# A change to a kernel

A Trainium2 kernel in raw Bass. Each change is traced through the code before it is run; then its result is given, and at the end why.

## The inputs

From the reference program:

~~~python
D_MODEL = 1024
BATCH = 1
SEQ = 1024
DEPTH = 2
DEC_BATCH = 8
DEC_SEQ = 1
PAST_LEN = 256
PAGE_SIZE = 128
HA = 4
DA = 128
WA = HA * DA
HB = 4
DKB = 64
DVB = 64
WB = HB * DVB
DC = 256
CONV_W = 31
D_FF = 2816
FFN_CONV_W = 3
Q_BLOCK = 128
RET_CHUNK = 128
ROPE_BASE = 10000.0
EPS = 1e-6
COL_SIZES = (WA, WA, WA, HA, HB * DKB, HB * DKB, WB, WB, DC, DC)
N_IN = sum(COL_SIZES)
kernel_name = 'hybrid_fox_retnet_conformer_decoder_step'
F32 = jnp.float32
_drawn_inputs = setup_inputs
def setup_inputs(seed: int = 0) -> dict:
    key = jax.random.key(seed)
    ks = jax.random.split(key, 32)
    n_pages = PAST_LEN // PAGE_SIZE
    n_used = DEC_BATCH * n_pages
    n_pool = n_used + (n_used + 3) // 4
    perm = jax.random.permutation(ks[0], n_pool)
    page_table = perm[:n_used].reshape(DEC_BATCH, n_pages).astype(jnp.int32)
    def nrm(k, shape, s):
        return jax.random.normal(k, shape, F32) * s
    return {
        'x_prompt': nrm(ks[1], (BATCH, SEQ, D_MODEL), 1.0),
        'x_sample': nrm(ks[2], (DEC_BATCH, DEC_SEQ, D_MODEL), 1.0),
        'cache_k': nrm(ks[3], (DEPTH, n_pool, PAGE_SIZE, HA, DA), 1.0),
        'cache_v': nrm(ks[4], (DEPTH, n_pool, PAGE_SIZE, HA, DA), 1.0),
        'cache_logf': jax.nn.log_sigmoid(4.0 + nrm(ks[5], (DEPTH, n_pool, PAGE_SIZE, HA), 1.0)),
        'state_ret': nrm(ks[6], (DEPTH, DEC_BATCH, HB, DKB, DVB), 0.5),
        'state_conv': nrm(ks[7], (DEPTH, DEC_BATCH, CONV_W - 1, DC), 1.0),
        'state_ffn_conv': nrm(ks[8], (DEPTH, DEC_BATCH, FFN_CONV_W - 1, 2 * D_FF), 1.0),
        'page_table': page_table,
        'c_prompt': nrm(ks[9], (BATCH, D_MODEL), 1.0),
        'c_sample': nrm(ks[10], (DEC_BATCH, D_MODEL), 1.0),
        'ada_w': nrm(ks[11], (DEPTH, D_MODEL, 6 * D_MODEL), 0.5 * D_MODEL ** -0.5),
        'ada_b': nrm(ks[12], (DEPTH, 6 * D_MODEL), 0.02),
        'norms': 1.0 + nrm(ks[13], (DEPTH, 4, D_MODEL), 0.1),
        'w_in': nrm(ks[14], (DEPTH, D_MODEL, N_IN), D_MODEL ** -0.5),
        'b_f': 4.0 + nrm(ks[15], (DEPTH, HA), 0.5),
        'ret_gn_g': 1.0 + nrm(ks[16], (DEPTH, WB), 0.1),
        'conv_w': nrm(ks[17], (DEPTH, CONV_W, DC), CONV_W ** -0.5),
        'conv_b': nrm(ks[18], (DEPTH, DC), 0.02),
        'conv_ln_g': 1.0 + nrm(ks[19], (DEPTH, DC), 0.1),
        'conv_ln_b': nrm(ks[20], (DEPTH, DC), 0.02),
        'w_o': nrm(ks[21], (DEPTH, D_MODEL, D_MODEL), D_MODEL ** -0.5),
        'ffn_up': nrm(ks[22], (DEPTH, D_MODEL, 2 * D_FF), D_MODEL ** -0.5),
        'ffn_conv_w': nrm(ks[23], (DEPTH, FFN_CONV_W, 2 * D_FF), FFN_CONV_W ** -0.5),
        'ffn_conv_b': nrm(ks[24], (DEPTH, 2 * D_FF), 0.02),
        'ffn_down': nrm(ks[25], (DEPTH, D_FF, D_MODEL), D_FF ** -0.5),
    }
def setup_inputs(seed=0):
    import zlib
    import numpy as np
    out = dict(_drawn_inputs(seed))
    spreads = {}
    factors = {'cache_logf': 3.351, 'conv_b': 4.886, 'conv_ln_b': 8.0, 'ffn_conv_b': 5.34}
    for name, (base, spread) in spreads.items():
        noise = np.random.default_rng([zlib.crc32(name.encode()), seed]).standard_normal(out[name].shape)
        drawn = base * np.exp(spread * noise) if base else spread * noise
        out[name] = __import__('jax').numpy.asarray(drawn.astype(out[name].dtype))
    for name, factor in factors.items():
        out[name] = (out[name] * factor).astype(out[name].dtype)
    return out
~~~

## The kernel

This version passes the check below. Parts that the changes do not touch are left out, as marked.

~~~python
from contextlib import ExitStack
import numpy as np
import concourse.bass as bass
from concourse import mybir
F32 = mybir.dt.float32
F32R = mybir.dt.float32r
BF16 = mybir.dt.bfloat16
I32 = mybir.dt.int32
ALU = mybir.AluOpType
ACT = mybir.ActivationFunctionType
AX_X = mybir.AxisListType.X
P = 128
D_MODEL, TP, S, DEPTH = 1024, 1024, 8, 2
NT = TP + S
KD = D_MODEL // P
HA, DA, HB, DB, DC = 4, 128, 4, 64, 256
# ... lines 17 to 19 left out
FT = D_FF // P
PAST, PAGE = 256, 128
NPG = PAST // PAGE
EPS = 1e-6
NC8 = TP // P
TC = NC8 + 1
# ... lines 26 to 29 left out
A_SCALE = DA ** -0.5
# ... lines 31 to 35 left out
HALVES = ((0, 512), (512, 1024))
# ... lines 37 to 47 left out
        at, n = CONST[name]
# ... lines 49 to 67 left out
    half = DB // 2
# ... lines 69 to 82 left out
        self.e, self.sem, self.n = e, sem, 0
# ... lines 84 to 105 left out
    last = None
# ... lines 107 to 120 left out
def const(k, name):
    at, n = CONST[name]
    return k.consts[:, at:at + n]
def bc(ap, axis, n):
    shape = list(ap.shape)
    shape.insert(axis, n)
    return ap.unsqueeze(axis).to_broadcast(shape)
def block_entry(k):
    nc, d = k.nc, k.dram
    with ExitStack() as ctx:
        sb = lambda n, s, t=F32: ctx.enter_context(nc.sbuf_tensor(k.tag + n, s, t))
        ps = lambda n, s, t=F32: ctx.enter_context(nc.psum_tensor(k.tag + n, s, t))
        sem = lambda n: ctx.enter_context(nc.semaphore(n))
# ... lines 134 to 138 left out
        loaded, const_loaded, turned, moved, csilu, cturned, zeroed = (
# ... lines 140 to 157 left out
            dve.tensor_copy(k.ident_bf[:, :], const(k, "ident"))
# ... lines 159 to 173 left out
        def _(pe):
            ident = const(k, "ident")
# ... lines 176 to 194 left out
V_ADA, V_NORM, V_CB, V_LG, V_LB, V_GN = 0, 48, 80, 82, 84, 86
def block_modulation(k, L):
# ... lines 197 to 201 left out
    with ExitStack() as ctx:
        sb = lambda n, s, t=F32: ctx.enter_context(nc.sbuf_tensor(k.tag + n, s, t))
# ... lines 204 to 207 left out
        sq = [sb(f"msq{i}", [P, NT]) for i in range(3)]
# ... lines 209 to 215 left out
        (product_done, row_ready, turned, added, c_ready, rows_loaded, rows_turned, scaled, summed, sums_ready, link_v) = (
            k.sem(n) for n in ("product_done", "row_ready", "turned", "added", "c_ready", "rows_loaded", "rows_turned", "scaled",
                               "summed", "sums_ready", "link_v"))
# ... lines 219 to 222 left out
        row = lambda a: a.rearrange("(r p) -> r p", p=P)
# ... lines 224 to 238 left out
        def _(pe):
            def turn(b):
# ... lines 241 to 322 left out
        last = pe.matmul(st[0:w, c:c + 1], tile[:, c * P:c * P + w], const(k, "ones")[:, 0:1],
                         start=(first and c == 0), stop=final, skip_group_check=True)
# ... lines 325 to 333 left out
    return dve.tensor_tensor(diag[:, :, :], bc(const(k, "ident"), 1, TC), bc(k.inv[:, :], 2, P), ALU.mult)
# ... lines 335 to 337 left out
        last = pe.matmul(rb[:, OFF + a:OFF + b], const(k, "ones"), flat[:, a:b], start=True, stop=True)
    return last
POOL_LOWS = (0, 2, 4, 6)
class Normed:
# ... lines 342 to 360 left out
    def on_act(self, act):
# ... lines 362 to 364 left out
        for kk in range(KD):
            act.wait_ge(self.h_scaled, kk + 1)
            ht, hi, bias = self.h[kk % 3], k.h_hi[:, kk, 0:TP], k.mod[:, self.shift, kk, 0:1]
# ... lines 368 to 403 left out
def block_project(k, L):
    nc, d = k.nc, k.dram
    tiles = [COL_CA + DC, COL_CA, COL_CA + DC + P, COL_CA + P] + [COL_BQ + P * j for j in range(6)]
    with ExitStack() as ctx:
        sb = lambda n, s, t=F32: ctx.enter_context(nc.sbuf_tensor(k.tag + n, s, t))
# ... lines 409 to 422 left out
        normed = Normed(k, slot[0], [u[:, 0, 0:TP], u[:, 1, 0:TP], swap[:, 0:TP]], hs, 0, 1)
        diag_ready, rb_ready = k.sem("diag_ready"), k.sem("rb_ready")
# ... lines 425 to 500 left out
        def _(pe):
            ident = const(k, "ident")
# ... lines 503 to 560 left out
        def _(act):
# ... lines 562 to 569 left out
            for i in range(nt):
# ... lines 571 to 597 left out
                elif 4 <= i < 8:
# ... lines 599 to 605 left out
                    for quad in range(4):
                        src = 32 * (quad ^ 1)
# ... lines 608 to 615 left out
        def _(dve):
# ... lines 617 to 666 left out
            for part, row, plus in ((2, 1, 0.0), (4, 2, 1.0), (5, 3, 0.0)):
                mod_gain(k, dve, part, row, plus).then_inc(k.quiet, 1)
PASS = ((0, 344), (344, 688), (688, NT))
NORM_COLS = ((0, 384), (384, 768), (768, NT))
N_TILES = 3 * HA + 2
N_PASS = 3 * N_TILES
ROW_AT = (0, 1, 0, 3, 0, 0, 0, 0)
ST = 400
def block_mixer(k, L):
    nc, d = k.nc, k.dram
    with ExitStack() as ctx:
        sb = lambda n, s, t=F32: ctx.enter_context(nc.sbuf_tensor(k.tag + n, s, t))
        ps = lambda n, s: ctx.enter_context(nc.psum_tensor(k.tag + n, s, F32))
        arena = k.x[:, :, :].rearrange("p a b -> p (a b)")
        q, kf = ([arena[:, NT * (2 * n + i):NT * (2 * n + i) + NT] for i in range(2)] for n in range(2))
        vf, bias = arena[:, 4 * NT:5 * NT], arena[:, 5 * NT:5 * NT + TP]
        k_tok, prob_t = (arena[:, 5 * NT + TP * n:5 * NT + TP * n + TP] for n in (1, 2))
        v_tok = [sb(f"v_tok{i}", [P, TP]) for i in range(2)]
        prob = [sb(f"prob{i}", [P, TP]) for i in range(2)]
# ... lines 686 to 698 stand in the diff
        gv, gy, gt = (sb(n, [P, TC * (HB + 1)]) for n in ("gv", "gy", "gt"))
        dense = [ps(f"dense{i}", [P, BANK]) for i in range(2)]
# ... lines 701 to 709 stand in the diff
             "state_loaded", "turned", "scored", "kz_done", "kv_moved", "att_done", "qxi_done", "ready", "up_ready",
             "state_done", "moved", "pre_link", "cum_ready", "qk_ready", "vst_ready", "samp_ready", "samp_link", "samp_read",
# ... lines 712 to 718 stand in the diff
        N_POOL = d["cache_k"].shape[1]
        (lf_loaded, e_ready, b_ready, lg_ready, qk_ready2, rows_ready, rows_link, neg_ready, exp_done, prob_ready, pt_ready) = (
            k.sem("p_" + n) for n in ("lf_loaded", "e_ready", "b_ready", "lg_ready", "qk_ready", "rows_ready", "rows_link", "neg_ready",
                                      "exp_done", "prob_ready", "pt_ready"))
        R = S * HA
# ... lines 724 to 730 stand in the diff
        LAST = N_PASS + 4
        def column(n):
            if n >= 3 * HA:
                return COL_BQ + P * (6 + n - 3 * HA)
            return (2 * HA * DA, 0, HA * DA)[n % 3] + DA * (n // 3)
        def phase(p):
            h, at = divmod(p - 9, 9)
            return (h, at) if p >= 9 and h < HA else (HA, p - 9 - 9 * HA) if p >= 9 else (-1, at)
# ... lines 739 to 743 left out
        def _(sp):
            def load(n):
                if n >= 3:
                    sp.wait_ge(lo_done, n - 2)
                src = w_in[:, :, column(n):column(n) + P] if n < N_TILES else w_o[:, :, P * (n - N_TILES):P * (n - N_TILES) + P]
# ... lines 749 to 751 left out
            def load_keys(h):
                if h == 0:
                    sp.wait_ge(tapped, 2 * CONV_W - TAPS_EARLY)
                elif h < 3:
                    sp.wait_ge(prod_done, 2 * h)
                else:
                    sp.wait_ge(scored, NC8 * 3)
                    sp.wait_ge(turned, 9)
                    sp.wait_ge(new_done, 9)
                for n in range(S * NPG):
                    sp.dma_start(pages[h][:, n % NPG, DA * (n // NPG):DA * (n // NPG) + DA],
                                 d["cache_k"][L, bass.ds(page(n), 1), :, h, :].rearrange("o p n -> p (o n)")).then_inc(k_loaded[h % 2], 16)
            def store(h):
                sp.wait_ge(tok_moved, 3 * h + 3)
                for name, src in (("k_prompt", k_tok), ("v_prompt", v_tok[h % 2])):
                    sp.dma_start(d[name][L, 0, :, h, :].rearrange("(c p) n -> p c n", p=P),
                                 src[:, :].rearrange("p (c n) -> p c n", n=P)).then_inc(stored, 16)
                for n, name in enumerate(("k_sample", "v_sample")):
                    sp.dma_start(d[name][L, :, 0, h, :], kv_new[:, n, :]).then_inc(stored, 16)
            load(1)
            for hh in range(2):
                sp.dma_start(s0[:, hh, :, :], d["state_ret"][L, :, 2 * hh:2 * hh + 2].rearrange(
                    "s h d e -> (h d) s e")).then_inc(state_loaded, 16)
            load(2)
# ... lines 776 to 812 left out
        def _(pe):
            ident, ones, pair = (const(k, n) for n in ("ident", "ones", "pair"))
# ... lines 815 to 863 left out
            def back(c):
                b = c % 2
                pe.wait_ge(kv_moved, c + 1)
                pe.wait_ge(att_done, c + 1)
                pe.wait_ge(qxi_done, c + 1)
# ... lines 869 to 875 stand in the diff
                    for hp in range(2):
                        pe.matmul(o_bank[64 * hp:64 * hp + 64, P * hh:P * hh + P], vt[b][:, P * hh + 64 * hp:P * hh + 64 * hp + 64],
# ... lines 878 to 883 left out
                for hh in range(2):
                    for hp in range(2):
                        cols = slice(P * hh + 64 * hp, P * hh + 64 * hp + 64)
                        last = pe.matmul(x_bank[64 * hp:64 * hp + 64, 64 * hh:64 * hh + 64], kz[b][:, cols], vt[b][:, cols],
                                         start=True, stop=True)
                last.then_inc(up_ready, 1)
            def turn_blocks(src):
# ... lines 891 to 905 stand in the diff
                else:
                    pe.wait_ge(p_moved, NC8 * h)
                pe.wait_ge(evac, 9 * h + 3)
                turn_blocks(vf)
            def turn_keys(h):
                pe.wait_ge(tok_moved, 3 * h + 1)
                pe.wait_ge(evac, 9 * h + 9)
                turn_blocks(kf[h % 2])
                if h == 0:
                    pe.wait_ge(r_moved, NC8)
                else:
                    pe.wait_ge(o_moved, NC8 * h)
                for n, src in enumerate((kf[h % 2], vf)):
# ... lines 919 to 926 stand in the diff
                pe.matmul(sc[:, a0 + n - P:a0 + n], k.ident_bf[:, :], k.mask_bf[:, :], start=True, stop=False, skip_group_check=True)
                for a, b in HALVES:
                    if a < n:
                        last = pe.matmul(sc[:, a0 + a:a0 + min(b, n)], q[h % 2][:, P * i:P * i + P], kf[h % 2][:, a:min(b, n)],
                                         start=(b < n), stop=True, skip_group_check=True)
                last.then_inc(scored, 1)
            def turn_probs(h, i):
                pe.wait_ge(normed, NC8 * h + i + 1)
                if i < 2:
                    pe.wait_ge(tok_moved, 3 * h + 2)
                else:
                    pe.wait_ge(p_moved, NC8 * h + (i - 1 if i < 4 else i))
                for c in range(i + 1):
                    to = score_cols(i)[0] + P * c
                    last = pe.transpose(turn[:, to:to + P], prob[i % 2][:, P * c:P * c + P], ident)
                last.then_inc(p_turned, 1)
            def values(h, i):
# ... lines 944 to 956 stand in the diff
                    row = P * (ROW_AT[i] + c)
                    last = pe.matmul(o_bank[:, at:at + P], v_tok[h % 2][:, P * c:P * c + P], prob_t[:, row:row + P],
                                     start=(c == 0), stop=(c == i))
                last.then_inc(o_ready, 1)
            def attention(h, at):
                if at == 0:
# ... lines 963 to 969 stand in the diff
                elif at == 1:
                    scores(h, 0)
                    scores(h, 1)
                    turn_keys(h)
                elif at == 2:
# ... lines 975 to 991 left out
                elif at == 6:
                    values(h, 4)
                    turn_probs(h, 5)
                    scores(h, 7)
# ... lines 996 to 1017 stand in the diff
                if n == 0:
                    pe.wait_ge(state_done, 1 + NC8)
# ... lines 1020 to 1044 left out
            def norm_rows(n):
                pe.wait_ge(g_diag, n + 1)
                a, b = NORM_COLS[n % 3]
                if n < 6:
                    for hp in range(2):
                        last = pe.matmul(x_bank[64 * hp:64 * hp + 64, 0:b - a], ones[:, 0:64], gdiag[hp][:, 0:b - a], start=True,
                                         stop=True)
                else:
                    last = pe.matmul(x_bank[:, 0:b - a], ones, gdiag[n % 2][:, 0:b - a], start=True, stop=True)
# ... lines 1054 to 1060 stand in the diff
                    pe.matmul(out, const(k, "after"), lf[:, :, pg, :], start=True, stop=False)
                    for later in range(pg + 1, NPG):
                        pe.matmul(out, ones, lf[:, :, later, :], start=False, stop=False)
                    last = pe.matmul(out, ones, e_new, start=False, stop=True)
# ... lines 1065 to 1072 left out
            def sample_probs():
# ... lines 1074 to 1076 left out
                pe.matmul(x_bank[:, 2 * R:3 * R], ones[0:R, :], dnew, start=True, stop=True).then_inc(pt_ready, 1)
            for p in range(LAST):
                if p < N_PASS:
                    dense_pass(p)
                h, at = phase(p)
                if p == 0:
                    samples()
                if 2 <= p <= 9:
# ... lines 1085 to 1090 stand in the diff
                    norm_sums(p - 12)
                if 11 <= p < 20:
# ... lines 1093 to 1100 stand in the diff
                    sample_rows()
                if p == 42:
                    sample_probs()
        @block.scalar
        def _(act):
            def high(n):
# ... lines 1107 to 1109 left out
                act.activation(k.w_hi[n % 2][:, :, :], k.w_raw[n % 2][:, :, :], ACT.Copy).then_inc(hi_done, 1)
            def move_pass(p):
# ... lines 1112 to 1118 left out
                if h >= 1 and t == 0:
                    if p % 3 == 0:
                        act.wait_ge(new_done, 3 * h)
                    act.wait_ge(turned, 3 * h - 2 if p % 3 < 2 else 3 * h)
                if h >= 2 and t == 1 and p % 3 == 0:
                    act.wait_ge(scored, NC8 * (h - 1))
                dst = (vf, q[h % 2], kf[h % 2])[t]
                act.activation(dst[:, a:b], out, ACT.Copy).then_inc(evac, 1)
            def ret_values(c):
                act.wait_ge(kz_done, c + 1)
# ... lines 1129 to 1135 stand in the diff
                               ACT.Copy).then_inc(r_moved, 1)
            def exp(h, i):
                act.wait_ge(neg, NC8 * h + i + 1)
                n = width(i)
                act.activation(prob[i % 2][:, 0:n], prob[i % 2][:, 0:n], ACT.Exp, scale=A_SCALE, bias=nb[:, i % 2:i % 2 + 1],
                               accum_out=rs[:, i % 2:i % 2 + 1]).then_inc(expd, 1)
            def move_probs(h, i):
                act.wait_ge(p_turned, NC8 * h + i + 1)
                act.wait_ge(o_ready, NC8 * h + (0 if i < 2 else 2 if i < 4 else i))
                a, n, row = score_cols(i)[0], width(i), P * ROW_AT[i]
                act.activation(prob_t[:, row:row + n], turn[:, a:a + n], ACT.Copy).then_inc(p_moved, 1)
            def attention(h, at):
# ... lines 1148 to 1155 stand in the diff
                elif at == 1:
                    act.wait_ge(turned, 3 * h + 2)
                    act.wait_ge(stored, 64 * h)
                    act.activation(k_tok, turn[:, :], ACT.Copy).then_inc(tok_moved, 1)
                    exp(h, 0)
                    exp(h, 1)
                    act.wait_ge(turned, 3 * h + 3)
                    act.activation(kv_new[:, :, :], o_bank[0:S, 0:2 * P].rearrange("p (a n) -> p a n", a=2),
                                   ACT.Copy).then_inc(tok_moved, 1)
                elif at <= 3:
                    move_probs(h, 2 * at - 4)
                    move_probs(h, 2 * at - 3)
                    for i in ((2, 3) if at == 2 else (4,)):
                        exp(h, i)
                else:
                    if at >= 5:
# ... lines 1172 to 1177 stand in the diff
                    act.wait_ge(g_centred, n + 1)
                    if n >= 2:
                        act.wait_ge(g_sq_used, n - 1)
                    act.activation(sq[n % 2][:, 0:b - a], qr[:, n // 3, a:b], ACT.Square).then_inc(g_sq, 1)
                else:
                    act.wait_ge(g_sq_used, n)
                    act.wait_ge(g_centred, n + 1)
                    for i in range(2):
                        act.activation(sq[i][:, 0:b - a], k.cat[:, 6 + i, a:b], ACT.Square).then_inc(g_sq, 1)
            high(1)
            for p in range(LAST):
# ... lines 1189 to 1196 left out
                    ret_values(p - 1)
                if 2 <= p <= 9:
# ... lines 1199 to 1204 stand in the diff
                    act.wait_ge(neg_ready, 1)
                    act.activation(rows, rows, ACT.Exp, bias=one[:, 1:2], accum_out=one[:, 2:3]).then_inc(exp_done, 1)
                if p == 33:
                    for j in range(2):
                        act.wait_ge(g_scaled, 11 + j)
                        act.activation(k.cat[:, 6 + j, :], k.cat[:, 6 + j, :], ACT.Silu, scale=k.vecs[:, 0, V_LG + j:V_LG + j + 1],
                                       bias=k.vecs[:, 0, V_LB + j:V_LB + j + 1]).then_inc(k.quiet, 1)
        @block.vector
        def _(dve):
# ... lines 1214 to 1217 left out
            def samples_in():
                dve.tensor_tensor(sq3(0), qs, ks, ALU.mult).then_inc(qk_ready, 1)
                for hh in range(2):
                    op = dve.tensor_tensor(vst[:, S * hh:S * hh + S, :], bc(const(k, "stack"), 1, S), bc(vs[:, hh, :], 2, DB), ALU.mult)
                    op.then_inc(k.quiet, 1) if hh == 0 else op.then_inc(vst_ready, 1)
# ... lines 1223 to 1229 stand in the diff
                    dve.tensor_tensor(vst[:, S * hh:S * hh + S, :], sc[:, 512 * hh:512 * hh + 512].rearrange(
                        "p (s e) -> p s e", s=S), bc(ks[:, hh, :], 2, DB), ALU.mult).then_inc(samp_link, 1)
                for hh in range(2):
                    dve.scalar_tensor_tensor(qr[:, hh, TP:NT], o_bank[:, S * hh:S * hh + S], const(k, "gone")[:, hh:hh + 1],
                                             small[:, 1, S * hh:S * hh + S], ALU.mult, ALU.add).then_inc(samp_read, 1)
                dve.wait_ge(samp_link, 3)
                for hh in range(2):
                    dve.scalar_tensor_tensor(s0[:, hh, :, :], s0[:, hh, :, :], const(k, "gone")[:, hh:hh + 1],
                                             vst[:, S * hh:S * hh + S, :], ALU.mult, ALU.add).then_inc(samp_link, 1)
            def prepare(c):
                b = c % 2
# ... lines 1241 to 1247 stand in the diff
                                  ALU.mult).then_inc(qxi_done, 1)
                dve.wait_ge(r_scored, c + 1)
                dve.tensor_tensor(att[b][:, :, :], sc[:, :].rearrange("p (a b) -> p a b", a=2)[:, :, 0:256],
                                  decay.rearrange("p (a b) -> p a b", a=2), ALU.mult).then_inc(att_done, 1)
            def update(c):
                dve.wait_ge(up_ready, c + 1)
                for hh in range(2):
                    op = dve.scalar_tensor_tensor(state[:, hh, :], state[:, hh, :], const(k, "gchunk")[:, hh:hh + 1],
# ... lines 1256 to 1275 stand in the diff
                if i >= 2:
                    dve.wait_ge(p_turned, g - 1)
                elif h >= 1:
                    dve.wait_ge(p_turned, NC8 * h)
                dve.tensor_tensor_reduce(out=prob[i % 2][:, 0:n], in0=sc[:, a:b], in1=bias[:, 0:n], scale=1.0,
                                         scalar=-3e38, op0=ALU.add, op1=ALU.max, accum_out=mx[:, i % 2:i % 2 + 1]).then_inc(top, 1)
                dve.wait_ge(top, g + 1)
                dve.tensor_scalar(nb[:, i % 2:i % 2 + 1], mx[:, i % 2:i % 2 + 1], -A_SCALE, None, ALU.mult).then_inc(neg, 1)
            def normalize(h, i):
                g, n = NC8 * h + i, width(i)
                dve.wait_ge(expd, g + 1)
                dve.reciprocal(rr[:, i % 2:i % 2 + 1], rs[:, i % 2:i % 2 + 1]).then_inc(summed, 1)
                dve.wait_ge(summed, g + 1)
                dve.tensor_scalar(prob[i % 2][:, 0:n], prob[i % 2][:, 0:n], rr[:, i % 2:i % 2 + 1], None, ALU.mult).then_inc(normed, 1)
# ... lines 1290 to 1313 left out
            def row_diag(n):
# ... lines 1315 to 1318 left out
                for hp in range(2 if n < 6 else 1):
                    if n < 6:
                        row = gy[:, 0:TC * HB].rearrange("p (c h) -> p c h", h=HB)[:, c0:c0 + blocks, 2 * (n // 3) + hp]
                    else:
                        row = gy[:, TC * HB + c0:TC * HB + c0 + blocks]
                    op = dve.tensor_tensor(gdiag[hp if n < 6 else n % 2][:, 0:P * blocks].rearrange("p (c n) -> p c n", n=P),
                                           bc(const(k, "ident"), 1, blocks), bc(row, 2, P), ALU.mult)
                    op.then_inc(k.quiet, 1) if n < 6 and hp == 0 else op.then_inc(g_diag, 1)
            def apply_rows(n):
                dve.wait_ge(g_rows, n + 1)
                a, b = NORM_COLS[n % 3]
                if n < 6:
                    dve.tensor_tensor(kr[:, n // 3, a:b], qr[:, n // 3, a:b], x_bank[:, 0:b - a], ALU.mult).then_inc(g_scaled, 1)
                else:
                    for i in range(2):
# ... lines 1334 to 1349 stand in the diff
            link = Link(dve, rows_link)
            def sample_terms():
                dve.tensor_tensor(e_new, bc(const(k, "ident")[:, P - S:P], 2, HA), bc(k.logf[:, 8 * HA:9 * HA], 1, S), ALU.mult).then_inc(e_ready, 1)
                dve.wait_ge(new_done, 3 * HA)
                dve.tensor_tensor(qk, k.q_new[:, :, :].rearrange("p h s -> p s h"), k.k_new[:, :, :].rearrange("p h s -> p s h"),
                                  ALU.mult).then_inc(qk_ready2, 1)
            def sample_logits():
                dve.wait_ge(b_ready, 1)
                dve.wait_ge(lg_done, 2 * HA)
                flat = k.lg[:, :, :, :].rearrange("p g s h -> p (g s h)")
                dve.scalar_tensor_tensor(flat, flat, A_SCALE, x_bank[:, 0:NPG * R], ALU.mult, ALU.add).then_inc(lg_ready, 1)
# ... lines 1361 to 1366 left out
            def sample_normalize():
# ... lines 1368 to 1371 left out
                dve.tensor_scalar(dnew, const(k, "ident")[0:R, 0:R], rows[:, PAST:PAST + 1], None, ALU.mult).then_inc(prob_ready, 1)
            def sample_turned():
                dve.wait_ge(pt_ready, 1)
                dve.tensor_copy(k.lg[:, :, :, :].rearrange("p g s h -> p (g s h)"), x_bank[:, 0:NPG * R]).then_inc(k.quiet, 1)
                v_new = k.v_new[:, :, :].rearrange("p h s -> p s h")
                dve.tensor_tensor(v_new, v_new, x_bank[:, 2 * R:3 * R].rearrange("p (s h) -> p s h", h=HA), ALU.mult).then_inc(k.quiet, 1)
# ... lines 1378 to 1382 left out
            clink = Link(dve, tapped)
            for p in range(LAST):
                h, at = phase(p)
                if p == 0:
# ... lines 1387 to 1392 stand in the diff
                    update(p - 2)
                if p >= 9:
# ... lines 1395 to 1405 left out
                    inverse()
                if 23 <= p < 32:
# ... lines 1408 to 1419 stand in the diff
                if p == 39:
                    sample_logits()
                if p == 40:
                    sample_top()
                if p == 41:
                    sample_normalize()
                if p == 42:
# ... lines 1427 to 1434 stand in the diff
HALF_PARTS = (((0, 512),), ((0, 260), (260, 520)))
OUT_SLOT = 2 * BANK
# ... lines 1437 to 1486 left out
    last = None
# ... lines 1488 to 1495 left out
class HalfJoin:
# ... lines 1497 to 1513 left out
            last = pe.matmul(self.st[0:w, c:c + 1], tile[:, c * P:c * P + w], const(self.k, "ones")[:, 0:1], start=True, stop=True,
                             skip_group_check=True)
# ... lines 1516 to 1530 left out
            link(dve.tensor_tensor(self.diag[:, 4 * P:4 * P + S].unsqueeze(1), const(k, "ident")[:, 0:S].unsqueeze(1),
                                   bc(self.y[:, 4:5], 2, S), ALU.mult))
        dve.tensor_tensor(self.diag[:, 0:4 * P].rearrange("p (a b) -> p a b", b=P), bc(const(k, "ident"), 1, 4),
                          bc(self.y[:, 0:4], 2, P), ALU.mult).then_inc(self.diag_ready, 1)
# ... lines 1535 to 1603 left out
    def act_norm(self, act):
# ... lines 1605 to 1608 left out
        for kk in range(KD):
            act.wait_ge(self.h_scaled, kk + 1)
            ht, hi, bias = self.ring[kk % 3][:, 0:512], k.h_hi[:, kk, self.cols], k.mod[:, shift, kk, 0:1]
# ... lines 1612 to 1620 left out
def block_tail(k, L):
    nc, d = k.nc, k.dram
    with ExitStack() as ctx:
        sb = lambda n, s, t=F32: ctx.enter_context(nc.sbuf_tensor(k.tag + n, s, t))
# ... lines 1625 to 1644 left out
        v_loaded, pt_moved, v_summed, orow_ready, turned, cat_done, samp_hi, samp_lo, x_back = (k.sem(n) for n in (
# ... lines 1646 to 1710 left out
        def _(pe):
            ident = const(k, "ident")
# ... lines 1713 to 1724 left out
            def sample_values(n):
# ... lines 1726 to 1728 left out
                s, pg = divmod(n, NPG)
# ... lines 1730 to 1866 left out
        def _(act):
# ... lines 1868 to 1920 left out
            def read_out(hf, i, half):
# ... lines 1922 to 1941 left out
                act.activation(t_ab[half][:, 0:w], raw[half][:, 2:2 + w], ACT.Identity, scale=vec[:, 3, c:c + 1],
                               bias=vec[:, 3, c + 2 * FT:c + 2 * FT + 1]).then_inc(tapped, 1)
# ... lines 1944 to 2134 left out
def block_exit(k):
    nc, d = k.nc, k.dram
    with ExitStack() as ctx:
        sb = lambda n, s, t=F32: ctx.enter_context(nc.sbuf_tensor(k.tag + n, s, t))
        ps = lambda n, s, t=F32: ctx.enter_context(nc.psum_tensor(k.tag + n, s, t))
        sem = lambda n: ctx.enter_context(nc.semaphore(n))
        yrow = sb("yrow", [P, TC, D_MODEL])
        bank = [ps(f"ybank{i}", [P, 512]) for i in range(2)]
        turned, moved, stored = sem("y_turned"), [sem("y_moved_dve"), sem("y_moved_act")], sem("y_stored")
# ... lines 2144 to 2146 left out
        def _(pe):
            for n, (c, half) in enumerate(steps):
# ... lines 2149 to 2151 left out
                for j in range(4):
                    src = k.x[:, 4 * half + j, P * c:P * c + w]
# ... lines 2154 to 2164 left out
        def _(act):
            for n in range(1, len(steps), 2):
# ... lines 2167 to 2169 left out
                act.activation(yrow[0:w, c, 512:1024], bank[1][0:w, :], ACT.Copy).then_inc(moved[1], 1)
        @block.sync
        def _(sp):
            for c in range(TC):
                sp.wait_ge(moved[0], c + 1)
                sp.wait_ge(moved[1], c + 1)
                if c < NC8:
                    sp.dma_start(d["y_prompt"][0, P * c:P * c + P, :], yrow[:, c, :]).then_inc(stored, 16)
                else:
                    sp.dma_start(d["y_sample"][:, 0, :], yrow[0:S, c, :]).then_inc(stored, 16)
            sp.wait_ge(stored, 16 * TC)
def trunk(nc, dram):
    k = K()
    k.nc, k.dram, k.tag = nc, dram, ""
    with ExitStack() as ctx:
# ... lines 2185 to 2190 stand in the diff
        k.pages = sb("pages", [1, S * NPG], I32)
        k.cT = sb("cT", [P, KD, 9])
# ... lines 2193 to 2196 left out
        k.ncum = sb("ncum", [P, NC8 * HA])
        k.q_new, k.k_new, k.v_new = (sb(n, [P, HA, S]) for n in ("q_new", "k_new", "v_new"))
# ... lines 2199 to 2210 left out
        k.sem = signal
# ... lines 2212 to 2218 left out
        for L in range(DEPTH):
# ... lines 2220 to 2225 left out
            with ExitStack() as wide:
                k.h_hi, k.h_lo = (wide.enter_context(nc.sbuf_tensor(k.tag + n, [P, KD, NT], F32R)) for n in ("h_hi", "h_lo"))
# ... lines 2228 to 2230 left out
            with ExitStack() as wide:
                k.h_hi, k.h_lo = (wide.enter_context(nc.sbuf_tensor(k.tag + n, [P, KD, NT], F32R)) for n in ("g_hi", "g_lo"))
# ... lines 2233 to 2265 left out
~~~

## The check

Each version is built for the chip and then run in the instruction-level simulator with its race detector on. The run must end, and the outputs must be finite and agree with the reference within bounds. A version can fail by a data race, a semaphore race, a deadlock, NaN or inf, wrong values, a read of memory that it has not written, or a refusal by the build. The simulator fills memory that was never written with NaN and refuses most reads of bytes that still belong to an earlier tile.

## Change 1, to the kernel above

~~~diff
--- before.py
+++ after.py
@@ -686,13 +686,15 @@
         kv_new = sb("kv_new", [S, 2, P])
         mx, nb, rs, rr = (sb(n, [P, 2]) for n in ("mx", "nb", "rs", "rr"))
         state = sb("state", [P, 2, DB])
-        kz, vt = ([sb(f"{n}{i}", [P, 2 * P]) for i in range(2)] for n in ("kz", "vt"))
+        kzvt = sb("kzvt", [P, S * DA])
+        kz, vt = ([kzvt[:, 2 * P * (2 * n + i):2 * P * (2 * n + i) + 2 * P] for i in range(2)] for n in range(2))
+        q_all = kzvt
         both_att = sb("att", [P, 2, 2, 2 * P])
         att = [both_att[:, i, :, :] for i in range(2)]
         prod = both_att[:, :, :, :].rearrange("p a b c -> p a (b c)")
         qxi = [sb(f"qxi{i}", [P, 2, P]) for i in range(2)]
         small = sb("small", [P, 2, 2 * S])
-        pre = sb("pre", [P, NC8 * HA])
+        pre = kzvt[:, 0:NC8 * HA]
         s0 = prob[0][:, :].rearrange("p (a s e) -> p a s e", a=2, s=S)
         vst = prob[1][:, :].rearrange("p (a e) -> p a e", e=DB)
         sq, gdiag = ([sb(f"{n}{i}", [P, 3 * P]) for i in range(2)] for n in ("gsq", "gdiag"))
@@ -701,9 +703,9 @@
         sc, turn, o_bank, x_bank = ps("sc", [P, 2 * BANK]), ps("turn", [P, 2 * BANK]), ps("o_bank", [P, BANK]), ps("x_bank", [P, BANK])
         loaded = [k.sem("m_loaded0"), k.sem("m_loaded1")]
         hi_done, lo_done, pass_done, evac = (k.sem("m_" + n) for n in ("hi_done", "lo_done", "pass_done", "evac"))
-        (turned, tok_moved, new_done, diag_ready, bias_ready, bias_moved, scored, top, neg, expd, summed, normed, p_turned,
+        (turned, tok_moved, new_done, bias_turned, bias_moved, bias_held, bias_loaded, scored, top, neg, expd, summed, normed, p_turned,
          p_moved, o_ready, o_moved, stored) = (k.sem("a_" + n) for n in (
-             "turned", "tok_moved", "new_done", "diag_ready", "bias_ready", "bias_moved", "scored", "top", "neg", "expd",
+             "turned", "tok_moved", "new_done", "bias_turned", "bias_moved", "bias_held", "bias_loaded", "scored", "top", "neg", "expd",
              "summed", "normed", "p_turned", "p_moved", "o_ready", "o_moved", "stored"))
         (state_loaded, r_turned, r_scored, kz_done, kv_moved, att_done, qxi_done, r_ready, up_ready, state_done, r_moved,
          pre_link, cum_ready, qk_ready, vst_ready, samp_ready, samp_link, samp_read, cum_read, ret_stored) = (k.sem("r_" + n) for n in (
@@ -712,7 +714,7 @@
              "cum_read", "stored"))
         g_ready, g_centred, g_sq, g_sums, g_sq_used, g_link, g_diag, g_rows, g_scaled, gate_done = (k.sem("g_" + n) for n in (
             "ready", "centred", "sq", "sums", "sq_used", "link", "diag", "rows", "scaled", "gate_done"))
-        tapped, q_spread, prod_done, lg_done = (k.sem(n) for n in ("tapped", "q_spread", "prod_done", "lg_done"))
+        tapped, q_held, q_loaded, prod_done, lg_done = (k.sem(n) for n in ("tapped", "q_held", "q_loaded", "prod_done", "lg_done"))
         pages = [k.cat[:, 4:6, 0:S * DA]] * 3 + [arena[:, 0:4 * NT].rearrange("p (a b) -> p a b", b=NT)[:, 0:4:2, 0:S * DA]]
         k_loaded = [k.sem(f"k_loaded{i}") for i in range(2)]
         w_o = d["w_o"][L].rearrange("(k p) n -> p k n", p=P)
@@ -724,7 +726,9 @@
         lf = sq[0][:, 0:NPG * R].rearrange("p (s g h) -> p s g h", s=S, g=NPG)
         e_new, qk = (sq[1][:, R * i:R * i + R].rearrange("p (s h) -> p s h", h=HA) for i in range(2))
         rows, dnew, one = gdiag[0][0:R, 0:PAST + 1], gdiag[1][0:R, 0:R], gdiag[1][0:R, R:R + 4]
-        SPREADS = {14: (0, 0), 20: (0, 1), 23: (1, 0), 29: (1, 1), 32: (2, 0), 33: (2, 1), 37: (3, 0), 38: (3, 1)}
+        bias_rows = sq[0][0:HA * NC8, 0:P]
+        Q_LOADS = {12: 0, 21: 1, 30: 2, 34: 3}
+        PRODUCTS = {14: (0, 0), 20: (0, 1), 23: (1, 0), 29: (1, 1), 32: (2, 0), 33: (2, 1), 37: (3, 0), 38: (3, 1)}
         qr, kr, vr = k.q_ret, k.k_ret, k.v_ret
         block = ctx.enter_context(nc.Block())
         w_in = d["w_in"][L].rearrange("(k p) n -> p k n", p=P)
@@ -869,7 +873,7 @@
                 pe.wait_ge(state_done, c + 1)
                 if c == 0:
                     pe.wait_ge(samp_read, 2)
-                    pe.wait_ge(cum_read, 1)
+                    pe.wait_ge(bias_moved, 1)
                 else:
                     pe.wait_ge(r_moved, c)
                 for hh in range(2):
@@ -891,15 +895,9 @@
                 for c in range(NC8):
                     last = pe.transpose(turn[:, P * c:P * c + P], src[:, P * c:P * c + P], ident)
                 last.then_inc(turned, 1)
-            def spread_bias(h):
-                pe.wait_ge(diag_ready, h + 1)
-                if h == 0:
-                    pe.wait_ge(att_done, NC8)
-                else:
-                    pe.wait_ge(top, NC8 * h)
-                for a, b in HALVES:
-                    last = pe.matmul(sc[:, a:b], ones, bias[:, a:b], start=True, stop=True)
-                last.then_inc(bias_ready, 1)
+            def turn_bias():
+                pe.wait_ge(cum_read, 1)
+                pe.matmul(x_bank[0:HA * NC8, P:2 * P], k.ncum[:, :], ident, start=True, stop=True).then_inc(bias_turned, 1)
             def turn_values(h):
                 if h == 0:
                     pe.wait_ge(kv_moved, NC8)
@@ -919,8 +917,10 @@
                     last = pe.matmul(o_bank[0:S, P * n:P * n + P], src[:, TP:NT], ident, start=True, stop=True)
                 last.then_inc(turned, 1)
             def scores(h, i):
-                if i == 0:
-                    pe.wait_ge(bias_moved, h + 1)
+                if i == 0 and h == 0:
+                    pe.wait_ge(att_done, NC8)
+                elif i == 0:
+                    pe.wait_ge(top, NC8 * h)
                 elif i >= 2:
                     pe.wait_ge(top, NC8 * h + (i - 1 if i < 4 else i))
                 a0, n = score_cols(i)[0], width(i)
@@ -944,13 +944,9 @@
                 pe.wait_ge(p_moved, NC8 * h + i + 1)
                 if i < 4:
                     pe.wait_ge(tok_moved, 3 * h + 3)
-                    if i == 0 and h in (1, 2):
-                        pe.wait_ge(prod_done, 2 * h)
                     if i == 2:
                         pe.wait_ge(o_moved, NC8 * h + 2)
                 else:
-                    if i == 4 and h < 2:
-                        pe.wait_ge(prod_done, 2 * h + 1)
                     pe.wait_ge(o_moved, NC8 * h + i)
                 at = P * (i % 4)
                 for c in range(i + 1):
@@ -963,7 +959,6 @@
                     if h >= 1:
                         values(h - 1, 7)
                     if h < HA:
-                        spread_bias(h)
                         turn_values(h)
                 elif h == HA:
                     return
@@ -996,22 +991,6 @@
                 else:
                     values(h, at - 2)
                     turn_probs(h, at - 1)
-            def spread_query(p):
-                h, half = SPREADS[p]
-                ph, at = phase(p)
-                pe.wait_ge(new_done, 3 * h + 2)
-                if h >= 2:
-                    pe.wait_ge(g_scaled, 12)
-                    pe.wait_ge(prod_done, 2 * h + half)
-                elif at == 2:
-                    pe.wait_ge(tok_moved, 3 * ph + 3)
-                else:
-                    pe.wait_ge(o_moved, NC8 * ph + 4)
-                for j in range(4):
-                    s = 4 * half + j
-                    last = pe.matmul((x_bank if h >= 2 else o_bank)[:, P * j:P * j + P], k.q_new[:, h, s:s + 1].to_broadcast([P, P]), ident,
-                                     start=True, stop=True)
-                last.then_inc(q_spread, 1)
             def norm_mean(n):
                 if n == 6:
                     pe.wait_ge(tapped, 2 * CONV_W - TAPS_EARLY)
@@ -1054,7 +1033,7 @@
                 last.then_inc(g_rows, 1)
             def sample_bias():
                 pe.wait_ge(e_ready, 1)
-                pe.wait_ge(prod_done, 2 * HA)
+                pe.wait_ge(g_scaled, 12)
                 pe.wait_ge(lf_loaded, 16 * S * NPG)
                 for pg in range(NPG):
                     out = x_bank[:, R * pg:R * pg + R]
@@ -1085,6 +1064,8 @@
                     back(p - 2)
                 if 1 <= p <= 8:
                     front(p - 1)
+                if p == 1:
+                    turn_bias()
                 if p >= 9:
                     attention(h, at)
                 if 12 <= p < 21:
@@ -1093,8 +1074,6 @@
                     norm_mean(p - 11)
                 if 23 <= p < 32:
                     norm_rows(p - 23)
-                if p in SPREADS:
-                    spread_query(p)
                 if p == 39:
                     sample_bias()
                 if p == 40:
@@ -1129,7 +1108,7 @@
                 if c >= 2:
                     act.wait_ge(up_ready, c - 1)
                 at = BANK * (c % 2) + 256
-                act.activation(vt[c % 2][:, :], turn[:, at:at + 256], ACT.Copy).then_inc(kv_moved, 1)
+                act.activation(vt[c % 2], turn[:, at:at + 256], ACT.Copy).then_inc(kv_moved, 1)
             def ret_out(c):
                 act.wait_ge(r_ready, c + 1)
                 act.activation(qr[:, :, P * c:P * c + P], o_bank[:, 0:256].rearrange("p (a b) -> p a b", a=2),
@@ -1148,8 +1127,6 @@
                 if h == HA:
                     return
                 if at == 0:
-                    act.wait_ge(bias_ready, h + 1)
-                    act.activation(bias, sc[:, :], ACT.Copy).then_inc(bias_moved, 1)
                     act.wait_ge(turned, 3 * h + 1)
                     act.wait_ge(o_ready, NC8 * h)
                     act.activation(v_tok[h % 2][:, :], turn[:, :], ACT.Copy).then_inc(tok_moved, 1)
@@ -1172,6 +1149,27 @@
                         move_probs(h, at - 1)
                     if at <= 6:
                         exp(h, at + 1)
+                    if at == 7 and h < HA - 1:
+                        load_bias(h + 1)
+            def hold_bias():
+                act.wait_ge(bias_moved, 1)
+                act.dma_start(k.bias_hold[L].rearrange("h (c n) -> (h c) n", n=P), bias_rows).then_inc(bias_held, 16)
+            def load_bias(h):
+                if h == 0:
+                    act.wait_ge(bias_held, 16)
+                else:
+                    act.wait_ge(top, NC8 * h)
+                act.dma_start(bias, k.bias_hold[L, h:h + 1].to_broadcast([P, TP])).then_inc(bias_loaded, 16)
+            def hold_query(h):
+                act.wait_ge(new_done, 3 * h + 2)
+                act.dma_start(k.q_hold[L, h], k.q_new[:, h, :]).then_inc(q_held, 16)
+            def load_query(h):
+                act.wait_ge(q_held, 16 * (h + 1))
+                if h == 0:
+                    act.wait_ge(up_ready, NC8)
+                else:
+                    act.wait_ge(prod_done, 2 * h)
+                act.dma_start(q_all[:, :], k.q_hold[L, h:h + 1].rearrange("o n s -> o (n s)").to_broadcast([P, S * DA])).then_inc(q_loaded, 16)
             def squares(n):
                 a, b = NORM_COLS[n % 3]
                 if n < 6:
@@ -1199,6 +1197,14 @@
                     ret_out(p - 2)
                 if p >= 9 and not (p < N_PASS and at == 0 and h < HA and h >= 1):
                     attention(h, at)
+                if p == 2:
+                    hold_bias()
+                if p == 4:
+                    load_bias(0)
+                if p % 9 == 6 and p // 9 < HA:
+                    hold_query(p // 9)
+                if p in Q_LOADS:
+                    load_query(Q_LOADS[p])
                 if 11 <= p < 20:
                     squares(p - 11)
                 if p == 41:
@@ -1223,7 +1229,9 @@
                 dve.memset(state[:, :, :], 0.0).then_inc(state_done, 1)
             def samples_out():
                 dve.wait_ge(cum_ready, 1)
-                dve.tensor_scalar(k.ncum[:, :], x_bank[:, 0:NC8 * HA], -1.0 / A_SCALE, None, ALU.mult).then_inc(cum_read, 1)
+                dve.tensor_scalar(k.ncum[:, :].rearrange("p (h c) -> p h c", h=HA),
+                                  x_bank[:, 0:NC8 * HA].rearrange("p (c h) -> p h c", h=HA), -1.0 / A_SCALE, None,
+                                  ALU.mult).then_inc(cum_read, 1)
                 dve.wait_ge(samp_ready, 1)
                 slink(dve.tensor_tensor(sq3(1), turn[:, BANK:BANK + 2 * S].rearrange("p (a s) -> p a s", a=2), vs, ALU.mult))
                 for hh in range(2):
@@ -1241,7 +1249,7 @@
                 dve.wait_ge(r_turned, c + 1)
                 if c >= 2:
                     dve.wait_ge(up_ready, c - 1)
-                dve.tensor_tensor(kz[b][:, :].rearrange("p (h e) -> p h e", h=HB),
+                dve.tensor_tensor(kz[b].rearrange("p (h e) -> p h e", h=HB),
                                   turn[:, BANK * b:BANK * b + 256].rearrange("p (h e) -> p h e", h=HB), bc(zeta, 2, DB),
                                   ALU.mult).then_inc(kz_done, 1)
                 dve.tensor_tensor(qxi[b][:, :, :], qr[:, :, P * c:P * c + P], xi.rearrange("p (a b) -> p a b", a=2),
@@ -1256,20 +1264,17 @@
                                                   x_bank[:, 64 * hh:64 * hh + 64], ALU.mult, ALU.add)
                     op.then_inc(k.quiet, 1) if hh == 0 else op.then_inc(state_done, 1)
                 dve.wait_ge(state_done, c + 2)
+            def move_bias():
+                dve.wait_ge(bias_turned, 1)
+                dve.tensor_copy(bias_rows, x_bank[0:HA * NC8, P:2 * P]).then_inc(bias_moved, 1)
             def new_token(h, t):
                 dve.wait_ge(evac, 9 * h + 3 * t + 3)
                 src, dst = ((vf, k.v_new), (q[h % 2], k.q_new), (kf[h % 2], k.k_new))[t]
                 dve.tensor_copy(dst[:, h, :], src[:, TP:NT]).then_inc(new_done, 1)
-            def bias_diag(h):
-                if h == 0:
-                    dve.wait_ge(cum_read, 1)
-                row = k.ncum[:, h:NC8 * HA:HA]
-                dve.tensor_tensor(bias.rearrange("p (c n) -> p c n", n=P), bc(const(k, "ident"), 1, NC8), bc(row, 2, P),
-                                  ALU.mult).then_inc(diag_ready, 1)
             def top_of(h, i):
                 g, n, (a, b) = NC8 * h + i, width(i), score_cols(i)
                 if i == 0:
-                    dve.wait_ge(bias_moved, h + 1)
+                    dve.wait_ge(bias_loaded, 16 * (h + 1))
                     if h == 0:
                         dve.wait_ge(ret_stored, 32)
                 dve.wait_ge(scored, g + 1)
@@ -1334,16 +1339,19 @@
                         op = dve.tensor_tensor(k.cat[:, 6 + i, a:b], k.cat[:, 6 + i, a:b], x_bank[:, 0:b - a], ALU.mult)
                         op.then_inc(g_scaled, 1)
             def multiply(p):
-                h, half = SPREADS[p]
+                h, half = PRODUCTS[p]
                 if half == 0:
                     dve.wait_ge(k_loaded[h % 2], 16 * S * NPG * (h // 2 + 1))
                 if 2 * h + half >= 1:
                     dve.wait_ge(lg_done, 2 * h + half)
-                dve.wait_ge(q_spread, 2 * h + half + 1)
-                dve.tensor_tensor(prod, pages[h][:, :, 512 * half:512 * half + 512], bc((x_bank if h >= 2 else o_bank)[:, :], 1, NPG),
-                                  ALU.mult).then_inc(prod_done, 1)
+                dve.wait_ge(q_loaded, 16 * (h + 1))
+                q_half = q_all[:, :].rearrange("p (n s) -> p s n", s=S)[:, 4 * half:4 * half + 4, :]
+                for pg in range(NPG):
+                    op = dve.tensor_tensor(prod[:, pg, :].rearrange("p (s n) -> p s n", n=DA),
+                                           pages[h][:, pg, 512 * half:512 * half + 512].rearrange("p (s n) -> p s n", n=DA), q_half, ALU.mult)
+                    op.then_inc(k.quiet if pg == 0 else prod_done, 1)
             def reduce(p):
-                h, half = SPREADS[p]
+                h, half = PRODUCTS[p]
                 dve.wait_ge(prod_done, 2 * h + half + 1)
                 dve.tensor_reduce(k.lg[:, :, 4 * half:4 * half + 4, h], prod.rearrange("p g (s n) -> p g s n", n=DA), AX_X,
                                   ALU.add).then_inc(lg_done, 1)
@@ -1387,6 +1395,8 @@
                     samples_out()
                 if 1 <= p <= 8:
                     prepare(p - 1)
+                if p == 1:
+                    move_bias()
                 if 1 <= p <= 2 * CONV_W - TAPS_EARLY:
                     clink(conv_tap(k, dve, TAPS_EARLY + p - 1))
                 if 2 <= p <= 9:
@@ -1408,12 +1418,12 @@
                     apply_rows(p - 23)
                 if 22 <= p < 31:
                     row_diag(p - 22)
-                if p in SPREADS:
+                if p in PRODUCTS:
                     multiply(p)
                 if p >= 9:
                     for i in tops:
                         normalize(h, i)
-                if p in SPREADS:
+                if p in PRODUCTS:
                     reduce(p)
                 if p == 38:
                     sample_terms()
@@ -1427,8 +1437,6 @@
                     sample_turned()
                 if p % 3 == 2 and p < 9 * HA:
                     new_token(p // 9, p % 9 // 3)
-                if p % 9 == 8 and p // 9 < HA:
-                    bias_diag(p // 9)
                 if p in (39, 42):
                     gate((p - 39) // 3)
 HALF_AT, HALF_W, HALF_BASE, HALF_TILES = (0, 512), (512, 520), (0, 252), (4, 5)
@@ -2185,6 +2193,8 @@
         sb = lambda n, s, t=F32: ctx.enter_context(nc.sbuf_tensor(k.tag + n, s, t))
         k.x = sb("x_res", [P, KD, NT])
         k.x_hold = nc.dram_tensor("x_hold", (P, KD * NT), F32).ap()
+        k.bias_hold = nc.dram_tensor("bias_hold", (DEPTH, HA, TP), F32).ap()
+        k.q_hold = nc.dram_tensor("q_hold", (DEPTH, HA, DA, S), F32).ap()
         k.cat = sb("cat", [P, KD, NT])
         k.consts = sb("consts", [P, N_CONST])
         k.ident_bf, k.mask_bf = sb("ident_bf", [P, P], BF16), sb("mask_bf", [P, P], BF16)
~~~

### Trace

1. Hunks in order.
- 686: `kz`, `vt`, `pre` become views of one `kzvt` [128, 1024]; `q_all` is the whole of it.
- 701/712: semaphores `diag_ready`, `bias_ready`, `q_spread` go; `bias_turned`, `bias_held`, `bias_loaded`, `q_held`, `q_loaded` come.
- 724: `bias_rows` = `sq[0][0:32, 0:128]`; `Q_LOADS`; `SPREADS` becomes `PRODUCTS`.
- 869: `back(0)` waits `bias_moved` instead of `cum_read`.
- 891: `spread_bias` goes; `turn_bias` writes `x_bank[0:32, 128:256]`.
- 919, 944, 963: waits of `scores` and `values`, and one call.
- 996–1093: `spread_query` goes; `sample_bias` waits `g_scaled` 12; `turn_bias` at p=1.
- 1129–1199: ACT loses the bias copy and gains four DMA helpers through `bias_hold` and `q_hold`.
- 1223–1427: `ncum` order becomes (h c); `move_bias` comes, `bias_diag` goes; `multiply` reads `q_all`.
- 2185: two DRAM tensors.

2. Views. `2 * P * (2 * n + i)` gives kz at columns 0 and 256, vt at 512 and 768, ending at 1024 = S*DA. Disjoint. SBUF shrinks by the 128 bytes per partition of `pre`. `pre` is `kzvt[:, 0:32]`, inside kz[0]. Can `prepare(0)` overwrite it before the cumulative matmul has read it? The first kz write is DVE at p=1, after `samples_out` at p=0 with `dve.wait_ge(cum_ready, 1)`, the semaphore for the sums in `x_bank`. The matmuls that produce it are left out, but the name and that wait order the write.

3. `ncum`. Output "p (h c) -> p h c" and input "p (c h) -> p h c" both have shape [128, 4, 8], so column 8h+c holds chunk c of head h. The matmul with `k.ncum[:, :]` as stationary operand and `ident` moving gives out[m, n] = ncum[n, m]: 32 rows, 128 columns, 512 bytes in one bank. Row 8h+c is chunk c of head h. The DRAM view "h (c n) -> (h c) n" stores it there, so row h of `bias_hold[L]` is the 1024-long row that ones times the diagonal formed before.

4. `x_bank` collision? PE writes after `pe.wait_ge(cum_read, 1)`, so DVE has finished reading the sums. DVE copies after `bias_turned`. The next printed PE write there is `back(0)` at p=2, after `pe.wait_ge(bias_moved, 1)`. `front(0)` at p=1 comes before `turn_bias`. `start=True` clears bits in quadrant 0, as the Trainium skill's PSUM page describes, but the sums were already consumed and `back` uses `start=True, stop=True`. Nothing is lost.

5. Cycle at p=1/2? DVE: `prepare(0)` needs `front(0)`, then `move_bias` needs `turn_bias`, which is directly after `front(0)` and needs only DVE p=0. ACT at p=2 waits for `bias_moved` from DVE p=1. No edge returns.

6. `bias_rows` lies in `sq[0]`. The next printed writer is `squares(0)` on ACT at p=11; ACT passed `act.wait_ge(bias_held, 16)` at p=4, so the DMA has finished reading. The samples' `sq3(1)` is followed by reads of `small[:, 1, ...]`, which indicates that it is a view of `small`. The definition of `sq3` is left out.

7. `bias` is now written at p=4 rather than p=8. Columns 5*NT to 5*NT+1024 of `arena` belong to no other printed view: q, kf, vf end at 5*NT and `k_tok` begins at 5*NT+TP. The conv taps read elsewhere: `load_keys(0)` waits for `tapped` before filling `k.cat[:, 4:6]`. Whether the residual is already held in DRAM is decided in lines left out, but ACT overwrites `vf` in the same arena from pass 0.
Later loads: `load_bias(1)` at p=16 waits `top` 8, all head-0 readers done; `load_bias(3)` at p=34 waits 24. `top_of(h, 0)` waits `16 * (h + 1)`. One load is in flight at a time, so no partial count can meet a wait. For `at == 7`, `exp(h, 7)` at `at == 6` already needed `neg` 8h+8, so `top` is reached: no deadlock.

8. `scores(h, 0)` lost `bias_moved`. Is `sc` free? h=0: `att_done` 8 means DVE has read the last retention scores; h≥1: `top` 8h means all eight tops of the previous head are read. Are q and kf evacuated? The old wait implied it through the ACT queue; `turn_keys` with `evac` 9h+9 comes only after scores 0 and 1. Those two need columns 0:256 only: passes 9h+3 and 9h+6, that is `evac` 9h+7. Earlier on PE, `turn_values` waits `kv_moved` 8 (h=0, ACT iteration 8) or `p_moved` 8h (`move_probs(h-1, 7)`, ACT iteration 9h+8 at `at == 8`). The ACT queue is strict FIFO by the Trainium skill's PSUM page, and pass 9h+6 is moved well before; DVE's `new_token` waits confirm that pace. The exact place of `move_pass` is left out, but two passes of margin remain. The suspicion closes on the ACT queue.

9. `o_bank`: the dropped `prod_done` waits in `values` guarded only DVE's reading of spread queries. `multiply` no longer touches that bank. `tok_moved`, `o_moved` and `kv_new` waits remain. In `x_bank`, the last norm reader is `apply_rows(8)`; `g_scaled` totals 6 + 3*2 = 12, so `sample_bias` at p=39 is ordered by its new wait.

10. Query store. h=0: new_token at DVE p=5 makes `new_done` 2; ACT at p=6 waits for 2. h=3: p=32 makes 11, ACT at p=33 waits for 11. ACT order on `q_held` is hold 0 (6), load 0 (12), hold 1 (15), load 1 (21), hold 2 (24), load 2 (30), hold 3 (33), load 3 (34): every hold is waited for before the next is issued. This meets the Trainium skill's DMA warning about two transfers sharing a semaphore.

11. Overwriting kz/vt with q. `load_query(0)` waits `up_ready` 8. In `back(7)` the reads of vt for `o_bank` and of kz/vt for `x_bank` all precede or form that increment, and matmuls complete in program order. The writes of kz and vt precede those reads. The same wait frees `both_att` for `prod`, through `q_loaded` into `multiply(14)`.
`load_query(1)` waits `prod_done` 2 (DVE p=20), `load_query(2)` 4 (p=29), `load_query(3)` 6 (p=33); ACT stands at 21, 30, 34, after its own attention work. The DVE steps need ACT work of earlier or equal phases only, so no cycle appears.

12. Product. `q_hold` holds index n*8+s; "p (n s) -> p s n" steps 1 in s and 8 in n. For half=1, s = 4..7. Shapes are [128, 4, 128] for output, page and query. `pages` is s-major with n inside, so products match the former spread. Both SBUF inputs start in partition 0. Page 0 increments `k.quiet`, page 1 `prod_done`. Does `reduce` see page 0? DVE is FIFO and the wait falls on the later instruction, whose start waits for the pipe to empty, so page 0 is finished too. WAR on `prod` is covered by `lg_done`.

13. Operands: the zero-step DRAM sources here are allowed for a DMA, and their rows are contiguous 4 KiB; the ACT queue is HWDGE and casts nothing. Two more semaphores are needed; their total is left out.

14. Forecast: no fault was found. The riskiest new access is the query load over kz/vt, closed by `act.wait_ge(up_ready, NC8)`; next is `scores(h, 0)` without `bias_moved`, closed through `kv_moved`/`p_moved` and the ACT queue. The remaining doubt is in lines left out.

Verdict before the run: it passes the check (chance of passing: 80 in 100).

### Result

The version passed the check.

## Why change 1 passed

A near version failed with a data race:

~~~text
PsumBankConflict: PSUM bank conflict (core 0): DVE READ(L0/x_bank) and the earlier Activation READ(L0/x_bank) both use PSUM bank 7, partitions 0-31, and nothing orders them: the earlier instruction is Activation instruction #99 and engine DVE is only synchronized with Activation instructions through #94.
Prior Instruction I-5540 : ACT Activation wait:S[signal11]>=1 out=[dt.float32@L0/gsq0_set:[[384, 32], [1, 128]]] in=[dt.float32@L0/x_bank_set+128:[[512, 32], [1, 128]], 0, 1, 0] func=ActivationFunctionType.Copy  update:S[signal12]++1
[cut]
~~~

From that version to this one (the hunks that bear on the fault; 9 others are left out):

~~~diff
--- before.py
+++ after.py
@@ -874,5 +874,5 @@
                 if c == 0:
                     pe.wait_ge(samp_read, 2)
-                    pe.wait_ge(cum_read, 1)
+                    pe.wait_ge(bias_moved, 1)
                 else:
                     pe.wait_ge(r_moved, c)
@@ -1157,6 +1153,4 @@
                         load_bias(h + 1)
             def hold_bias():
-                act.wait_ge(bias_turned, 1)
-                act.activation(bias_rows, x_bank[0:HA * NC8, P:2 * P], ACT.Copy).then_inc(bias_moved, 1)
                 act.wait_ge(bias_moved, 1)
                 act.dma_start(k.bias_hold[L].rearrange("h (c n) -> (h c) n", n=P), bias_rows).then_inc(bias_held, 16)
@@ -1266,4 +1265,7 @@
                     op.then_inc(k.quiet, 1) if hh == 0 else op.then_inc(state_done, 1)
                 dve.wait_ge(state_done, c + 2)
+            def move_bias():
+                dve.wait_ge(bias_turned, 1)
+                dve.tensor_copy(bias_rows, x_bank[0:HA * NC8, P:2 * P]).then_inc(bias_moved, 1)
             def new_token(h, t):
                 dve.wait_ge(evac, 9 * h + 3 * t + 3)
@@ -1391,4 +1396,6 @@
                 if 1 <= p <= 8:
                     prepare(p - 1)
+                if p == 1:
+                    move_bias()
                 if 1 <= p <= 2 * CONV_W - TAPS_EARLY:
                     clink(conv_tap(k, dve, TAPS_EARLY + p - 1))
~~~

The weakest place is the bias row in `x_bank`. `turn_bias` writes `x_bank[0:HA * NC8, P:2 * P]`, and soon after, `back(0)` and DVE's `update(0)` use columns 0:128 of that bank. Here DVE evacuates it: `move_bias` waits for `bias_turned`, copies and increments `bias_moved`, and `back(0)` has `pe.wait_ge(bias_moved, 1)` before it writes the bank. `update(0)` comes later on the same DVE queue and waits for `up_ready`. The three accesses form one chain.

In the near version ACT's `hold_bias` did the copy, and `back(0)` waited for `cum_read` in place of `bias_moved`. The message names the ACT instruction I-5540, reading x_bank+128 as 32 partitions of 128 columns, beside a DVE read of the same bank; that read is likely `update(0)`. Its `up_ready` said nothing about ACT's copy.

The columns are disjoint, but the message's rule, and the Trainium skill's PSUM page, is bank and quadrant, with read against read included. The new wait alone could not have mended the old form: on ACT, `hold_bias` stands after `ret_out(0)`, which needs `back(0)`, so that wait would close a cycle (not run).

On a chip. No chip run of this version is shown, and a pass in the simulator leaves that open.

The trace in hindsight. Step 4 decided it: DVE copies after `bias_turned`, and `back(0)` waits for `bias_moved`. Step 5 rightly found no cycle. Step 14 ranked the query load riskiest; the near run points at `x_bank`.

Step 12 is false in "whose start waits for the pipe to empty": the Trainium skill's VectorE page says the DRAIN is no visibility fence and an unheld next op starts earlier. The order there rests on the FIFO queue and the wait for page 1's `prod_done`.

Recounted and right: `g_scaled` 12, `new_done` 2 and 11, `top` 8 and 24, `up_ready` 8.

Steps 2, 6, 7, 8 and 13 leaned on left-out lines (sums, `sq3`, residual, `move_pass`, semaphore total); the pass settles those doubts for the simulator.

To carry over. When a copy out of a PSUM bank is added, check every other engine's next access to that bank and quadrant, reads and disjoint columns included, for a wait that covers that copy's completion.
